# A change to a kernel

A Trainium2 kernel in Tile. Each change is traced through the code before it is run; then its result is given, and at the end why.

## The inputs

From the reference program:

~~~python
D_MODEL = 2048
BATCH = 1
SEQ = 256
DEPTH = 1
MLA_HEADS = 8
QK_NOPE = 128
QK_ROPE = 64
V_HEAD = 128
Q_LORA = 512
KV_LORA = 512
ROPE_THETA = 10000.0
Q_BLOCK = 128
GDN_HEADS = 8
GDN_DK = 128
GDN_DV = 128
CONV_WIDTH = 4
CHUNK = 64
GDN_QK = GDN_HEADS * GDN_DK
GDN_V = GDN_HEADS * GDN_DV
CONV_CH = 2 * GDN_QK + GDN_V
D_FF = ((8 * D_MODEL // 3 + 255) // 256) * 256
EPS = 1e-6
IN_SIZES = (Q_LORA, KV_LORA, QK_ROPE, GDN_QK, GDN_QK, GDN_V, GDN_V, GDN_HEADS, GDN_HEADS, 2 * D_MODEL)
IN_WIDTH = Q_LORA + KV_LORA + QK_ROPE + 2 * GDN_QK + 2 * GDN_V + 2 * GDN_HEADS + 2 * D_MODEL
N_MIXERS = 3
EXPAND = 2
D_INNER = EXPAND * D_MODEL
CHUNK_2 = 128
A_GROUPS = 8
A_GROUP_DIM = D_INNER // A_GROUPS
B_GROUPS = 8
B_GROUP_DIM = D_INNER // B_GROUPS
POOL_WINDOWS = (2, 4, 8, 16)
C_GROUPS = len(POOL_WINDOWS)
C_GROUP_DIM = D_INNER // C_GROUPS
_drawn_inputs = setup_inputs
def setup_inputs(seed=0):
    out = dict(first_inputs(seed))
    for name, value in second_inputs(seed + 1).items():
        if name != "x":
            out[name + "_2"] = value
    return out
def setup_inputs(seed=0):
    import zlib
    import numpy as np
    out = dict(_drawn_inputs(seed))
    spreads = {}
    factors = {'b_ada': 5.264,
     'norm_mix': 8.0,
     'norm_ffn': 8.0,
     'q_a_norm': 8.0,
     'kv_a_norm': 8.0,
     'gdn_norm': 8.0,
     'a_v_gain_2': 6.228}
    for name, (base, spread) in spreads.items():
        noise = np.random.default_rng([zlib.crc32(name.encode()), seed]).standard_normal(out[name].shape)
        drawn = base * np.exp(spread * noise) if base else spread * noise
        out[name] = jnp.asarray(drawn.astype(out[name].dtype))
    for name, factor in factors.items():
        out[name] = (out[name] * factor).astype(out[name].dtype)
    return out
~~~

## The kernel

This version passes the check below. Parts that the changes do not touch are left out, as marked.

~~~python
import math
from collections import deque
from contextlib import ExitStack
import numpy as np
import concourse.bass as bass
import concourse.tile as tile
from concourse import mybir
from concourse._compat import with_exitstack
F32 = mybir.dt.float32
F32R = mybir.dt.float32r
I32 = mybir.dt.int32
AF = mybir.ActivationFunctionType
ALU = mybir.AluOpType
AX = mybir.AxisListType
PSUM = bass.MemoryType.PSUM
P = 128
T = 256
NT = T // P
D = 2048
KD = D // P
DFF = 5632
DIN = 4096
H = 8
EPS = 1e-6
NB = 512
NW = 64
NW2 = 4
BACKLOG = 2.5
APART = 8 * (16 * P + 16)
C_C, C_NMIX, C_NFFN, C_QN, C_KVN, C_CONV, C_BS, C_BADA = 0, 16, 32, 48, 52, 56, 152, 160
N_COLS = 224
K_ID, K_ONES, K_SEL, K_U = 0, 128, 256, 258
K_STRICT, K_AMASK, K_LEV = K_U + 128, K_U + 256, K_U + 640
K_ROPE = K_LEV + 256
N_CONST = K_ROPE + 128
# ... lines 36 to 57 left out
def two_pi_parts():
    rest, parts = 2.0 * math.pi, []
    for _ in range(3):
        e = math.floor(math.log2(rest)) - 11
        part = math.floor(rest / 2.0 ** e) * 2.0 ** e
        parts.append(part)
        rest -= part
    return parts
class Pace:
    def __init__(self):
        self.t = {"PE": 0.0, "ACT": 0.0, "DVE": 0.0, "POOL": 0.0, "SP": 0.0, "DMA": 0.0, "DGE": 0.0}
        self.written, self.read, self.alias = {}, {}, {}
        self.end = 0.0
    def key(self, ap):
        n = ap.tensor.name
        return self.alias.get(n, n)
    def dma(self, queue, nbytes, reads, writes):
        start = self.start("DMA", self.t[queue], reads, writes)
        self.t[queue] = start + 0.05
        self.t["DGE"] = max(self.t["DGE"], start) + 0.48
        self.t["DMA"] = max(self.t["DMA"], self.t["DGE"] + 0.65)
        self.op("DMA", max(nbytes / 360e3, 0.06), reads, writes, 0.4)
    def op(self, eng, cost, reads, writes, after=0.0):
        end = self.start(eng, self.t[eng], reads, writes) + cost
        self.t[eng] = end
        end += after
        for a in reads:
            self.read.setdefault(self.key(a), {})[eng] = end
        for a in writes:
            self.written[self.key(a)] = end, eng
            self.read[self.key(a)] = {}
        self.end = max(self.end, end)
        return end
    def start(self, eng, start, reads, writes):
        w = [self.key(a) for a in writes]
        for k in [self.key(a) for a in reads] + w:
            end, by = self.written.get(k, (0.0, eng))
            if by != eng or eng in ("DVE", "ACT"):
                start = max(start, end)
        for k in w:
            for by, end in self.read.get(k, {}).items():
                if by != eng:
                    start = max(start, end)
        return start
class Paced:
    def __init__(self, engine, name, pace):
        self.engine, self.name, self.pace = engine, name, pace
    def __getattr__(self, what):
        fn = getattr(self.engine, what)
# ... lines 107 to 143 left out
def block_kernel(ctx, tc, A):
    nc = tc.nc
    pace = Pace()
# ... lines 147 to 149 left out
    cp = ctx.enter_context(tc.tile_pool(name="cp", bufs=1))
    sp = ctx.enter_context(tc.tile_pool(name="sp", bufs=1))
    wk = ctx.enter_context(tc.tile_pool(name="wk", bufs=1))
    first_phase = ExitStack()
    p1 = first_phase.enter_context(tc.tile_pool(name="p1", bufs=1))
    ps_g = ctx.enter_context(tc.tile_pool(name="ps_g", bufs=4, space=PSUM))
    ps_m = ctx.enter_context(tc.tile_pool(name="ps_m", bufs=4, space=PSUM))
    dr = ctx.enter_context(tc.tile_pool(name="dr", bufs=1, space=bass.MemoryType.DRAM))
    count = [0]
    second = []
    def name(s):
        count[0] += 1
        return f"{s}_{count[0]}"
    def wt(shape=(P, NB), dt=F32, s="w"):
        return wk.tile(list(shape), dt, tag="w", bufs=NW, name=name(s))
    def wt2(shape=(P, NB), dt=F32, s="w"):
        return second[0].tile(list(shape), dt, tag="w2", bufs=NW2, name=name(s))
    def small(n, s="s"):
        return cp.tile([P, n], F32, tag=f"small{n}", bufs=3 if n >= 64 else 10, name=name(s))
    def keep(shape, s, dt=F32):
        return cp.tile(list(shape), dt, tag=s, bufs=1, name=s)
    def bc(ap, n):
        return ap.unsqueeze(len(ap.shape)).broadcast_to(list(ap.shape) + [n])
    def mid(ap, n):
        return ap.unsqueeze(1).broadcast_to([ap.shape[0], n, ap.shape[1]])
    now = [0.0]
    banks_free = [0.0] * 4
    def mbank(shape=(P, NB)):
        assert banks_free
        banks_free.remove(min(banks_free))
        return ps_m.tile(list(shape), F32, tag="m", name=name("m"))
    def full(n=1):
        return sum(b <= now[0] for b in banks_free) < n
    def done(n=1):
        for _ in range(n):
            banks_free.append(pace.end)
    cols = keep([P, N_COLS], "cols")
    sync.dma_start(out=cols, in_=A["cols"])
    con = keep([P, N_CONST], "con")
# ... lines 189 to 193 left out
    zero = keep([P, NB], "zero")
# ... lines 195 to 200 left out
    def rsqrt(m, n, s="rs", iters=3):
        t = cp.tile([P, n], I32, tag=f"rsi{n}", bufs=3, name=name("rsi"))
        y = small(n, s)
        a = small(n, "rsa")
        dve.tensor_scalar(out=t, in0=m.bitcast(I32), scalar1=1, scalar2=None, op0=ALU.logical_shift_right)
        dve.tensor_scalar(out=y.bitcast(I32), in0=t, scalar1=-1, scalar2=0x5F3759DF, op0=ALU.mult, op1=ALU.add)
        for _ in range(iters):
            dve.scalar_tensor_tensor(out=a, in0=y, scalar=-0.5, in1=y, op0=ALU.mult, op1=ALU.mult)
            dve.tensor_tensor(out=a, in0=a, in1=m, op=ALU.mult)
            dve.scalar_tensor_tensor(out=y, in0=a, scalar=1.5, in1=y, op0=ALU.add, op1=ALU.mult)
        return y
    def tanh_half(x, out):
        act.activation(out=out, in_=x, func=AF.Tanh, scale=0.5)
    def copy(out, x):
        act.activation(out=out, in_=x, func=AF.Copy)
    def split(src, s, alloc=None):
        alloc = alloc or wt
        h, l = alloc((P, 4, P), F32R, s + "h"), alloc((P, 4, P), F32R, s + "l")
        copy(h, src)
        dve.tensor_tensor(out=l, in0=src, in1=h.bitcast(F32), op=ALU.subtract)
        return h, l
    def tpose4(nat, n=4):
        b = mbank((P, 4, P))
        for k in range(n):
            pe.transpose(b[:, k, :], nat[:, k * P:(k + 1) * P] if len(nat.shape) == 2 else nat[:, k, :], ident)
        return b
    stream = deque()
    loaded = deque()
    ready = deque()
    RAW, AHEAD = 6, 4
    rings = {}
    def ring(x, s, n):
        rings[s] = rings.get(s, -1) + 1
        pace.alias[x.tensor.name] = f"{s}{rings[s] % n}"
    def load():
        while stream and len(loaded) + sum(r[0] == "side" for r in ready) < RAW:
            src, shape, fn, on_pe = stream.popleft()
            raw = None
            if src is not None:
                raw = sp.tile([P] + shape, F32, tag="raw", bufs=RAW, name=name("raw"))
                ring(raw, "raw", RAW)
                sync.dma_start(out=raw, in_=src)
            loaded.append((raw, fn, on_pe))
    def process():
        load()
        while loaded:
            raw, fn, on_pe = loaded.popleft()
            if on_pe:
                ready.append(("side", raw, fn))
                continue
            if fn is not None:
                pace.end = 0.0
                fn(raw)
                load()
                continue
            h = sp.tile(list(raw.shape), F32R, tag="wh", bufs=AHEAD, name=name("wh"))
            l = sp.tile(list(raw.shape), F32R, tag="wl", bufs=AHEAD, name=name("wl"))
            ring(h, "wh", AHEAD)
            ring(l, "wl", AHEAD)
            copy(h, raw)
            dve.tensor_tensor(out=l, in0=raw, in1=h.bitcast(F32), op=ALU.subtract)
            ready.append((h, l))
            load()
            return
    def sides():
        while ready and ready[0][0] == "side":
            _, raw, fn = ready.popleft()
            pace.end = 0.0
            fn(raw)
            load()
    late = []
    active = []
    ready_at = {}
    def spawn(g, first=False):
        ready_at[id(g)] = pace.end
        active.insert(0 if first else len(active), g)
    def spawn_first(g):
        spawn(g, True)
    def chains(force=False):
        if force:
            events = list(ready_at.values()) + banks_free + [pace.t["DVE"] - BACKLOG]
            events = [e for e in events if e > now[0]]
            now[0] = max(pace.t["PE"], min(events) if events else now[0])
        else:
            now[0] = pace.t["PE"]
        ran = True
        while ran:
            ran = False
            for g in list(active):
                if ready_at.get(id(g), 0.0) > now[0] or pace.t["DVE"] > now[0] + BACKLOG:
                    continue
                pace.end = 0.0
                r = next(g, "done")
                if r == "done":
                    active.remove(g)
                    del ready_at[id(g)]
                elif r != "wait":
                    ready_at[id(g)] = pace.end
                    ran = True
    def tick(mm):
        sides()
        while sum(r[0] != "side" for r in ready) < AHEAD and (stream or loaded):
            n = len(stream) + len(loaded)
            process()
            if n == len(stream) + len(loaded):
                break
        sides()
        now_, late[:] = late[:], []
        h, l = ready.popleft()
        mm(h, l, 0)
        for f in now_:
            pace.end = 0.0
            f()
        chains()
        mm(h, l, 1)
        chains()
    def idle():
        now_, late[:] = late[:], []
        for f in now_:
            pace.end = 0.0
            f()
        chains(True)
    def until(cond):
        n = 0
        while not cond():
            idle()
            n += 1
            assert n < 4000
    def settle():
        until(lambda: not late and not active)
    def gemm(units, stat, then, width=NB, halves=None):
        banks = [ps_g.tile([P, width], F32, tag="g", name=name("g")) for _ in range(NT)]
        for b in banks:
            ring(b, "g", 4)
        halves = halves or range(2 * units)
        for n in halves:
            u, i = n // 2, n % 2 * 2
            until(lambda: stat[u] is not None and None not in stat[u] and (stat is not hT or n < hready[0]))
            def mm(h, l, k):
                for t in range(NT):
                    xh, xl = stat[u][t]
                    first, last = n == halves[0] and k == 0, n == halves[-1] and k == 1
                    pe.matmul(banks[t], xh[:, i + k, :], h[:, k, :], start=first, stop=False)
                    pe.matmul(banks[t], xh[:, i + k, :], l[:, k, :], start=False, stop=False)
                    pe.matmul(banks[t], xl[:, i + k, :], h[:, k, :], start=False, stop=last)
            tick(mm)
        late.append(lambda: then(banks))
    def to_stat(dst, t, nat, s, alloc=None):
        while full():
            yield "wait"
        b = tpose4(nat)
        yield 0.0
        dst[t] = split(b, s, alloc)
        done()
        yield 0.6
    w_m = A["w_in_m"]
    NFIRST = 12
    def weights(src, halves=None):
        return [(src[n // 2, n % 2], [2, src.shape[4]], None, False) for n in halves or range(2 * src.shape[0])]
    def first_weights(b, halves):
        return weights(A["w_in_s"] if b == "s" else w_m[b], halves)
    acc = {}
    def matvec(n, src, step, end):
        st = {}
        def begin(_):
            while not banks_free:
                chains(True)
            st["b"] = mbank((P, n))
            pe.matmul(st["b"], ident, zero[:, 0:n], start=True, stop=False)
        def product(i):
            def fn(raw):
                for g in range(4):
                    k, at = step(i, g)
                    pe.matmul(st["b"][32 * g:32 * g + 1, at:at + NB // 2], cact[:, k:k + 1], raw[:, g, :],
                              start=False, stop=i == len(src) - 1)
            return fn
        def go():
            yield 0.0
            r = wt((P, n), s="rows")
            copy(r, st["b"])
            done()
            yield 0.0
            yield from end(r)
        return ([(None, None, begin, True)] + [(s, [4, NB // 2], product(i), True) for i, s in enumerate(src)]
                + [(None, None, lambda _: spawn_first(go()), True)])
    def ada_first(part):
        if part < 2:
            return matvec(NB // 2, [A["w_ada0"][part, k].rearrange("p a b n -> p (a b) n") for k in range(KD // 2)],
                          lambda i, g: (2 * i + g // 2, 0), lambda r: first_h(part, r))
        return matvec(NB // 2, [A["w_ada1"][part - 2, k].rearrange("p a (b n) -> p (a b) n", b=2) for k in range(KD)],
                      lambda i, g: (i, 0), lambda r: first_h(part, r))
    def ada(chunk, after):
        src = A["w_ada"][chunk - 2]
        return matvec(NB, [src[j, k].rearrange("p (a b) -> p a b", a=4) for j in range(2) for k in range(KD)],
                      lambda i, g: (i % KD, i // KD * (NB // 2)), lambda r: after(chunk, r))
    def ada_late(chunk):
        acc = []
        def begin(_):
            for j in range(4):
                acc.append(wt(s="acc"))
                pool.memset(acc[j], 0.0)
                sync.dma_start(out=acc[j][0:1], in_=A["b_ada"][chunk:chunk + 1, j * NB:(j + 1) * NB])
        def step(j, k):
            def fn(raw):
                for i in range(2):
                    dve.scalar_tensor_tensor(out=acc[2 * j + i], in0=raw[:, i, :], scalar=cact[:, k:k + 1],
                                             in1=acc[2 * j + i], op0=ALU.mult, op1=ALU.add)
            return fn
        def go():
            out = []
            for j in range(4):
                while full():
                    yield "wait"
                b = mbank()
                pe.matmul(b, ones, acc[j], start=True, stop=True)
                yield 0.0
                r = wt(s="modrow")
                copy(r, b)
                done()
                out.append(r)
                yield 0.0
            rows[chunk] = out
        return ([(None, None, begin, False)]
                + [(A["w_ada"][chunk - 2, j, k].rearrange("p (a b) -> p a b", a=2), [2, NB], step(j, k), False)
                   for j in range(2) for k in range(KD)]
                + [(None, None, lambda _: spawn_first(go()), False)])
    rows = {}
    def mod_rows(chunk, r):
        sel = wt((P, 4, P), s="sel")
        dve.tensor_copy(sel, bc(ident[:, ::32], P))
        bias = [wt(s="bias") for _ in range(4)]
        for j in range(4):
            sync.dma_start(out=bias[j], in_=A["b_ada"][chunk:chunk + 1, j * NB:(j + 1) * NB].broadcast_to([P, NB]))
        yield 0.0
        for j in range(4):
            while full():
                yield "wait"
            b = mbank((P, 2, NB // 2))
            for i in range(2):
                pe.matmul(b[:, i, :], sel[:, 2 * (j % 2) + i, :], r[:, j // 2 * (NB // 2):(j // 2 + 1) * (NB // 2)],
                          start=True, stop=True)
            yield 0.0
            dve.tensor_tensor(out=bias[j], in0=b.rearrange("p a b -> p (a b)"), in1=bias[j], op=ALU.add)
            done()
            yield 0.0
            act.activation(out=bias[j], in_=bias[j], func=AF.Copy, scale=0.5)
        rows[chunk] = bias
    def mod_cols(chunk, r):
        while full():
            yield "wait"
# ... lines 451 to 454 left out
        yield 0.0
        o = keep([P, KD], f"mod{chunk}")
        at = C_BADA + (chunk - 1) * KD
        dve.tensor_tensor(out=o, in0=b.rearrange("p a b c -> p (a b c)"), in1=cols[:, at:at + KD], op=ALU.add)
        done()
        yield 0.1
        rows[chunk] = o
    def merge(main, side, upto):
        out, n = [], 0
        for i, e in enumerate(main):
            out.append(e)
            m = min(len(side), -(-(i + 1) * len(side) // upto))
            out += side[n:m]
            n = m
        return out + side[n:]
    first_blocks = ["s"] + list(range(NFIRST))
    FIRST_ORDER = ["s", 0, 1, 2, 3, 4, ("q", 0), 5, ("q", 1), 6, ("kv", 0), 7, ("kv", 2), 8, 9, 10, 11]
    SECOND_ORDER = [12, 13, ("q", 2), ("kv", 1), ("kv", 3), 14, 15, 16, 17]
    SLICES = [[0], [1], [2, 3], [4, 5], [6, 7]]
    start = ada_first(0)
    stream.extend(start)
    main = [[e for b in first_blocks for e in first_weights(b, s)] for s in SLICES[:4]]
    stream.extend(merge(main[0], ada_first(1), len(main[0]) - 4))
    for s in range(1, 4):
        stream.extend(merge(main[s], ada_first(s + 1), len(main[s]) - 4))
    m = []
    for b in FIRST_ORDER:
        m += weights(A["w_u" + b[0]][b[1]]) if isinstance(b, tuple) else first_weights(b, SLICES[4])
    for b in SECOND_ORDER:
        m += weights(A["w_u" + b[0]][b[1]] if isinstance(b, tuple) else w_m[b])
    for w in ("w_o_mla", "w_o_gdn"):
        m += [e for j in range(4) for e in weights(A[w][j])]
    stream.extend(merge(m, ada(3, mod_cols) + ada(4, mod_cols) + ada(2, mod_rows), len(m) - 4))
    stream.extend([e for j in range(4) for e in weights(A["w_o"][j])])
    stream.extend(merge([e for j in range(2 * DFF // NB) for e in weights(A["w_gate_up"][j])], ada_late(5), 160))
    stream.extend([e for j in range(4) for e in weights(A["w_down"][j])])
    stream.extend([e for j in range(24) for e in weights(A["a_w_in"][j])])
    stream.extend([e for j in range(4) for e in weights(A["a_w_out"][j])])
    cact = keep([P, KD], "cact")
    tanh_half(cols[:, C_C:C_C + KD], cact)
    dve.tensor_scalar(out=cact, in0=cact, scalar1=0.5, scalar2=0.5, op0=ALU.mult, op1=ALU.add)
    dve.tensor_tensor(out=cact, in0=cact, in1=cols[:, C_C:C_C + KD], op=ALU.mult)
    ssb = [mbank((P, 4, P)) for _ in range(NT)]
    for t in range(NT):
        tot = wt((P, 4, P), s="sq")
        act.activation(out=tot, in_=xT[0][t], func=AF.Square)
        for u in range(1, 4):
            sq = wt((P, 4, P), s="sq")
            act.activation(out=sq, in_=xT[u][t], func=AF.Square)
            dve.tensor_tensor(out=tot, in0=tot, in1=sq, op=ALU.add)
        pe.matmul(ssb[t].rearrange("p a b -> p (a b)"), ones, tot.rearrange("p a b -> p (a b)"), start=True, stop=True)
    ms = wt((P, NT, P), s="ms")
    for t in range(NT):
        dve.tensor_reduce(out=ms[:, t, :], in_=ssb[t].rearrange("p k t -> p t k"), axis=AX.X, op=ALU.add)
    done(NT)
    dve.tensor_scalar(out=ms, in0=ms, scalar1=1.0 / D, scalar2=EPS, op0=ALU.mult, op1=ALU.add)
    rsb = wt((P, NT, P), s="rsb")
    tmp = wt((P, NT, P), s="tmp")
# ... lines 513 to 517 left out
    def scale_x(u):
        for t in range(NT):
            dve.tensor_tensor(out=xT[u][t], in0=xT[u][t], in1=mid(rsb[:, t, :], 4), op=ALU.mult)
    hT = [None] * 4
    hready = [0]
    def first_h(part, r):
        n = 2 if part < 2 else 4
        u = max(part - 1, 0)
        k0 = 2 if part == 1 else 0
        at = 4 * u + k0
        while full():
# ... lines 529 to 560 left out
            yield 0.0
        for t in range(NT):
            dve.tensor_tensor(out=hT[u][t][1][:, s], in0=xT[u][t][:, s], in1=hT[u][t][0][:, s].bitcast(F32),
                              op=ALU.subtract)
        hready[0] = 2 * u + 2 if part else 1
        yield 0.0
    load()
    for _ in start:
        raw, fn, _ = loaded.popleft()
        fn(raw)
        load()
    scale_x(0)
    until(lambda: hready[0])
    act.dma_start(out=con[:, K_U:], in_=A["const"][:, K_U:])
    pos = keep([P, NT], "pos", I32)
    act.dma_start(out=pos, in_=A["positions"])
    gnorm = keep([P, P], "gnorm")
    act.dma_start(out=gnorm, in_=A["gdn_norm"].broadcast_to([P, P]))
    headv = keep([P, 16], "headv")
    act.dma_start(out=headv, in_=A["headv"].broadcast_to([P, 16]))
    rope = keep([P, NT, 64], "rope")
    parts = two_pi_parts()
    def rope_tables():
        posf = small(NT, "posf")
        dve.tensor_copy(posf, pos)
        for t in range(NT):
            ang = small(64, "ang")
            q = small(64, "q")
            qh = small(64, "qh")
            r = rope[:, t, :]
            big = 1.5 * 2.0 ** 23
            dve.tensor_scalar(out=ang, in0=con[:, K_ROPE:K_ROPE + 64], scalar1=posf[:, t:t + 1], scalar2=None,
                              op0=ALU.mult)
            dve.scalar_tensor_tensor(out=q, in0=ang, scalar=1.0 / (2.0 * math.pi),
                                     in1=con[:, K_ROPE + 64:K_ROPE + 128], op0=ALU.mult, op1=ALU.add)
            dve.tensor_scalar(out=q, in0=q, scalar1=big, scalar2=None, op0=ALU.add)
            dve.tensor_scalar(out=q, in0=q, scalar1=big, scalar2=None, op0=ALU.subtract)
            dve.tensor_scalar(out=qh, in0=q, scalar1=big * 4096.0, scalar2=None, op0=ALU.add)
            dve.tensor_scalar(out=qh, in0=qh, scalar1=big * 4096.0, scalar2=None, op0=ALU.subtract)
            dve.tensor_tensor(out=q, in0=q, in1=qh, op=ALU.subtract)
            yield 1.0
            x = ang
            for part in parts:
                for m in (qh, q):
                    dve.scalar_tensor_tensor(out=r, in0=m, scalar=-part, in1=x, op0=ALU.mult, op1=ALU.add)
                    x = r
            dve.scalar_tensor_tensor(out=r, in0=con[:, K_ROPE + 64:K_ROPE + 128], scalar=2.0 * math.pi, in1=r,
                                     op0=ALU.mult, op1=ALU.add)
            dve.tensor_scalar(out=r, in0=r, scalar1=math.pi, scalar2=-math.pi, op0=ALU.min, op1=ALU.max)
            yield 1.0
        act.activation(out=rope, in_=rope, func=AF.Sin)
        yield 0.0
    def rotate(out, x, t, heads):
        sin = mid(rope[:, t, 0:32], heads)
        cos = mid(rope[:, t, 32:64], heads)
        x1, x2 = x[:, :, 0:32], x[:, :, 32:64]
        for o, a, b, op in ((out[:, :, 0:32], x1, x2, ALU.subtract), (out[:, :, 32:64], x2, x1, ALU.add)):
            tmp = wt((P, heads, 32), s="rt")
            dve.tensor_tensor(out=o, in0=a, in1=cos, op=ALU.mult)
            dve.tensor_tensor(out=tmp, in0=b, in1=sin, op=ALU.mult)
            dve.tensor_tensor(out=o, in0=o, in1=tmp, op=op)
            yield 1.0 if heads > 1 else 0.3
    def spread(ap):
        return bass.AP(tensor=ap.tensor, offset=ap.offset, ap=[[P, P], [APART, 4], [1, P]])
    def blocks16(ap):
        return bass.AP(tensor=ap.tensor, offset=ap.offset, ap=[[16 * P + 16, 32], [P, 16], [1, 16]])
    part = {}
    dblk = {}
    for g in range(4):
        for n in "mt":
            dblk[g, n] = dr.tile([4, APART], F32, name=f"dblk{n}{g}")
            act.dma_start(out=spread(dblk[g, n]), in_=zero.rearrange("p (a b) -> p a b", a=4))
    def partial(b, s):
        width = 80 if b == "s" else NB
        def then(banks):
            for t in range(NT):
                if s == 0:
                    part[b, t] = wt((P, width), s="part")
                    copy(part[b, t], banks[t])
                else:
                    dve.tensor_tensor(out=part[b, t], in0=part[b, t], in1=banks[t], op=ALU.add)
        gemm(4, hT, then, width=width, halves=SLICES[s])
    def last_quarter(b, then):
        def go(banks):
            for t in range(NT):
                dve.tensor_tensor(out=part[b, t], in0=part[b, t], in1=banks[t], op=ALU.add)
            then([part[b, t] for t in range(NT)])
        gemm(4, hT, go, width=80 if b == "s" else NB, halves=SLICES[4])
    spawn(rope_tables())
    for s in range(4):
        for i, b in enumerate(first_blocks):
            partial(b, s)
            if i == 1 and s:
                scale_x(s)
    smallp = keep([P, NT, 80], "smallp")
    kpT = [None] * NT
    def k_pe():
        for t in range(NT):
            kp = wt((P, 2, 64), s="kp")
            yield from rotate(kp[:, 0:1, :], smallp[:, t, 0:64].unsqueeze(1), t, 1)
            dve.tensor_copy(kp[:, 1, :], kp[:, 0, :])
            yield 0.1
            while full():
                yield "wait"
            b = mbank((P, P))
            pe.transpose(b, kp.rearrange("p a b -> p (a b)"), ident)
            yield 0.0
            k_ = keep([P, P], f"kpT{t}")
            copy(k_, b)
            done()
            kpT[t] = k_
            yield 0.0
    beta = keep([P, NT, H], "beta")
    beta_h = keep([P, NT, H], "beta_h")
    gcum = keep([P, NT, H], "gcum")
    expg = keep([P, NT, H], "expg")
    gl = keep([P, NT, H], "gl")
    gates_done = []
    def delta_gates():
# ... lines 680 to 707 left out
    def small_done(nat):
        for t in range(NT):
            dve.tensor_copy(smallp[:, t, :], nat[t])
        spawn(delta_gates())
        spawn(k_pe())
# ... lines 713 to 767 left out
    def spill(tiles, s):
        d = dr.tile([len(tiles), P, NB], F32, name=f"spill_{s}")
        for i, x in enumerate(tiles):
            sync.dma_start(out=d[i], in_=x)
        def back():
            out = [wt(s=s) for _ in tiles]
            for i, x in enumerate(out):
                sync.dma_start(out=x, in_=d[i])
            return out
        return back
# ... lines 778 to 806 left out
    def solve16(half):
        bl, tm, tt = inv[half][:3]
        for i in range(1, 16):
            dve.tensor_tensor(out=tt[:, 0:i, 0:i], in0=tm[:, 0:i, 0:i].rearrange("p j c -> p c j"),
                              in1=bl[:, i, 0:i].unsqueeze(1).broadcast_to([64, i, i]), op=ALU.mult)
            dve.tensor_reduce(out=tm[:, i, 0:i], in_=tt[:, 0:i, 0:i], axis=AX.X, op=ALU.add, negate=True)
            if i == 11:
                yield 1.8
        dve.tensor_copy(tt, tm.rearrange("p a b -> p b a"))
        yield 0.2
        inv[half].append("solved")
    small_cache = {}
    quarters = []
    FLIGHT = 2
    def bc_small(tile3, hs):
        key = (id(tile3), hs.start)
        if key not in small_cache:
            s = cp.tile([P, NT, 2], F32, tag="scol", bufs=14, name=name("scol"))
            dve.tensor_copy(s, tile3[:, :, hs])
            small_cache[key] = s
        return bc(small_cache[key].rearrange("p a b -> p (a b)"), P)
    def flat(x):
        return x.rearrange("p a b c -> p (a b) c")
    def gdn(nat, g):
# ... lines 831 to 913 left out
        rq = cp.tile([P, 4], F32, tag="rq", bufs=4, name=name("rq"))
# ... lines 915 to 923 left out
        L = wt(F4, s="L")
# ... lines 925 to 927 left out
        ld = dr.tile([4, APART], F32, name=f"ld{g}")
# ... lines 929 to 940 left out
        if q == 0:
            inv[half] = [p1.tile([64, 16, 16], F32, tag=f"inv{i}", bufs=1, name=name("inv")) for i in range(3)]
# ... lines 943 to 945 left out
        while half not in inv:
# ... lines 947 to 951 left out
        def masked(lev):
            o = wt(F4, s="Lb")
            dve.tensor_tensor(out=o, in0=L, in1=mid(con[:, K_LEV + lev * P:K_LEV + (lev + 1) * P], 4), op=ALU.mult)
            return o
# ... lines 956 to 966 left out
        for src, dst, n in ((tt, Dm, "m"), (tm, Dt, "t")):
            sync.dma_start(out=blocks16(dblk[g, n]), in_=src[32 * q:32 * q + 32])
        yield 0.0
        for src, dst, n in ((tt, Dm, "m"), (tm, Dt, "t")):
            sync.dma_start(out=dst, in_=spread(dblk[g, n]))
        yield 0.0
        for lev in range(2):
            while full():
                yield "wait"
            X = mbank(F4)
# ... lines 977 to 987 left out
            Y = mbank(F4)
            for s in range(4):
                pe.matmul(Y[:, s, :], Dt[:, s, :], Xs[:, s, :], start=True, stop=True)
            Z = mbank(F4)
# ... lines 992 to 1001 left out
        X = mbank((P, 4, hh))
# ... lines 1003 to 1011 left out
        Y = mbank((P, 4, hh))
# ... lines 1013 to 1018 left out
        while g not in vb or full(2):
# ... lines 1020 to 1036 left out
        S = mbank((P, 2, P))
# ... lines 1038 to 1080 left out
        while half not in zz:
# ... lines 1082 to 1098 left out
    scale = float(192 ** -0.5)
    amask = con[:, K_AMASK:K_AMASK + 3 * P]
    def mla_natural(banks, r, s):
        out = []
        for t in range(NT):
            nat = wt(s=s)
            act.activation(out=nat, in_=banks[t], func=AF.Copy, scale=r[:, t:t + 1])
            out.append(nat)
        return out
    def transposed(nat, s, out):
        for t in range(NT):
            while full():
                yield "wait"
            b = tpose4(nat[t])
            yield 0.0
            o = wt((P, 4, P), s=s)
            copy(o, b)
            done()
            out.append(o)
            yield 0.0
    def q_pe(nat):
        for t in range(NT):
            r = wt(s="qpr")
            yield from rotate(r.rearrange("p (h d) -> p h d", h=H), nat[t].rearrange("p (h d) -> p h d", h=H), t, H)
            o = []
            while full():
                yield "wait"
            b = tpose4(r)
            yield 0.0
            o = wt((P, 4, P), s="qpT")
            copy(o, b)
            done()
            qpT[t] = o
            yield 0.0
    heads = {}
    def attention(hb):
        hi = [wt((P, 4, P), F32R, "yah") for _ in range(NT)]
        lo = [wt((P, 4, P), F32R, "yal") for _ in range(NT)]
        for i in range(4):
            h = 4 * hb + i
            r0 = 64 * (h % 2)
            while (full() or None in qpT or None in kpT or len(heads["q", hb]) < 2 or len(heads["k", hb]) < 2
                   or ("v", hb) not in heads):
                yield "wait"
# ... lines 1143 to 1191 left out
    def z_block(half):
        def then(nat):
            def go():
                tiles = []
                for t in range(NT):
                    th = wt((P, 4, P), s="zth")
                    tanh_half(nat[t], th.rearrange("p a b -> p (a b)"))
                    yield 0.0
                    o = wt((P, 4, P), s="zz")
                    dve.scalar_tensor_tensor(out=o.rearrange("p a b -> p (a b)"),
                                             in0=th.rearrange("p a b -> p (a b)"),
                                             scalar=1.0, in1=nat[t], op0=ALU.add, op1=ALU.mult)
                    dve.tensor_tensor(out=o, in0=o, in1=mid(gnorm, 4), op=ALU.mult)
                    tiles.append(o.rearrange("p a b -> p (a b)"))
                    yield 1.2
                zz[half] = spill(tiles, f"z{half}")
                yield 0.0
            spawn(go())
        return then
    def gate_a(j):
        def then(nat):
            for t in range(NT):
                tanh_half(nat[t], nat[t])
                ma[j, t] = nat[t]
        return then
    def q_block(hb):
        def then(banks):
            heads["q", hb] = []
            spawn(transposed(mla_natural(banks, lora_r["cq"], "qn"), "qnT", heads["q", hb]))
        return then
    def k_block(hb):
        def then(banks):
            heads["k", hb] = []
            spawn(transposed(mla_natural(banks, lora_r["ck"], "kn"), "knT", heads["k", hb]))
        return then
    def v_block(hb):
        def then(banks):
            heads["v", hb] = mla_natural(banks, lora_r["ck"], "va")
            spawn(attention(hb))
        return then
# ... lines 1232 to 1248 left out
    def up_block(b):
        x, s = (cqT, "cq") if b[0] == "q" else (ckT, "ck")
        until(lambda: s in lora_r)
        gemm(1, x, thens[b])
# ... lines 1253 to 1257 left out
    def gate_b(into, j):
        def then(banks):
            for t in range(NT):
                into[j, t] = wt(s="gate")
                tanh_half(banks[t], into[j, t])
        return then
# ... lines 1264 to 1268 left out
    def out_a(j):
        def then(banks):
            for t in range(NT):
                dve.scalar_tensor_tensor(out=ma[j, t], in0=ma[j, t], scalar=1.0, in1=banks[t],
                                         op0=ALU.add, op1=ALU.mult)
        return then
# ... lines 1275 to 1277 left out
    def out_b(j):
        def then(banks):
            for t in range(NT):
                dve.scalar_tensor_tensor(out=gb[j, t], in0=gb[j, t], scalar=1.0, in1=banks[t],
                                         op0=ALU.add, op1=ALU.mult)
                dve.tensor_tensor(out=gb[j, t], in0=gb[j, t], in1=ma[j, t], op=ALU.add)
                spawn_first(to_stat(mixT[j], t, gb[j, t], "mix"))
        return then
    for j in range(4):
        gemm(2, ybT, out_b(j))
    x1d = dr.tile([4, NT, P, NB], F32, name="x1d")
# ... lines 1289 to 1291 left out
    def x1_block(j, xin):
        def then(banks):
            for t in range(NT):
                tmp = wt(s="gm")
                dve.tensor_tensor(out=tmp, in0=banks[t], in1=rows[2][j], op=ALU.mult)
                dve.tensor_tensor(out=xin[t], in0=xin[t], in1=tmp, op=ALU.add)
                act.activation(out=tmp, in_=xin[t], func=AF.Square, accum_out=ssn[:, t, j:j + 1])
                spawn_first(go(t))
        def go(t):
            while full():
                yield "wait"
            b = tpose4(xin[t])
            sync.dma_start(out=x1d[j, t], in_=xin[t])
            yield 0.0
            o = wt((P, 4, P), s="x1T")
            copy(o, b)
            done()
            x1T[j][t] = o
            yield 0.0
# ... lines 1311 to 1321 left out
    def rms_cols(ss3, n=D):
        tot = small(NT, "tot")
        dve.tensor_reduce(out=tot, in_=ss3, axis=AX.X, op=ALU.add)
        dve.tensor_scalar(out=tot, in0=tot, scalar1=1.0 / n, scalar2=EPS, op0=ALU.mult, op1=ALU.add)
        return tot
# ... lines 1327 to 1348 left out
    second.append(ctx.enter_context(tc.tile_pool(name="wk2", bufs=1)))
    NF = DFF // NB
    aT = [[None] * NT for _ in range(NF)]
    sg = {}
    def gate_ff(j):
        def then(banks):
            for t in range(NT):
                sg[j, t] = wt(s="sg")
                act.activation(out=sg[j, t], in_=banks[t], func=AF.Silu)
        return then
    def up_ff(j):
        def then(banks):
            for t in range(NT):
                dve.tensor_tensor(out=sg[j, t], in0=sg[j, t], in1=banks[t], op=ALU.mult)
                spawn(to_stat(aT[j], t, sg[j, t], "aT", wt2 if 2 * j + t < 2 else wt))
        return then
# ... lines 1365 to 1369 left out
    yd = dr.tile([4, NT, P, NB], F32, name="yd")
    gT = [[None] * NT for _ in range(4)]
    def x2_block(j, x1, fn, an):
        def then(banks):
            for t in range(NT):
                tmp = wt(s="gd")
                dve.tensor_tensor(out=tmp, in0=banks[t], in1=rows[5][j], op=ALU.mult)
                dve.tensor_tensor(out=tmp, in0=tmp, in1=x1[t], op=ALU.add)
                spawn(go(t, tmp))
        def go(t, tmp):
            y = wt(s="y3")
            dve.tensor_tensor(out=y, in0=tmp, in1=fn, op=ALU.mult)
            ya_ = wt(s="y3a")
            dve.tensor_tensor(out=ya_, in0=y, in1=an, op=ALU.mult)
            yield 1.2
            act.activation(out=tmp, in_=tmp, func=AF.Square, accum_out=ssx[:, t, j:j + 1])
            act.activation(out=x1[t], in_=y, func=AF.Square, accum_out=ssy[:, t, j:j + 1])
            sync.dma_start(out=yd[j, t], in_=y)
            yield from to_stat(gT[j], t, ya_, "gT")
# ... lines 1389 to 1394 left out
        fn, an = wt(s="fn"), wt(s="an")
# ... lines 1396 to 1405 left out
    def norms():
        dve.tensor_copy(r3, rsqrt(rms_cols(ssx), NT, "rx"))
        m3 = small(NT, "m3")
        dve.tensor_reduce(out=m3, in_=ssy, axis=AX.X, op=ALU.add)
        dve.tensor_tensor(out=m3, in0=m3, in1=r3, op=ALU.mult)
        dve.tensor_tensor(out=m3, in0=m3, in1=r3, op=ALU.mult)
        dve.tensor_scalar(out=m3, in0=m3, scalar1=1.0 / D, scalar2=EPS, op0=ALU.mult, op1=ALU.add)
        dve.tensor_tensor(out=rg, in0=rsqrt(m3, NT, "rh"), in1=r3, op=ALU.mult)
    ssv = keep([P, NT, 8], "ssv")
    vn = {}
    def v_gm(g):
        def then(banks):
            if g == 0:
                norms()
            for t in range(NT):
                vn[g, t] = wt(s="vn")
                act.activation(out=vn[g, t], in_=banks[t], func=AF.Gelu_apprx_tanh, scale=rg[:, t:t + 1])
            for t in range(NT):
                sq = wt(s="vsq")
                act.activation(out=sq, in_=vn[g, t], func=AF.Square, accum_out=ssv[:, t, g:g + 1])
        return then
# ... lines 1427 to 1449 left out
    def u_gm(g):
        def then(banks):
            us = []
            for t in range(NT):
                us.append(wt(s="u"))
                act.activation(out=us[t], in_=banks[t], func=AF.Gelu_apprx_tanh, scale=rg[:, t:t + 1])
            def go():
                for t in range(NT):
                    while (g, t) not in sv:
                        yield "wait"
                    dve.scalar_tensor_tensor(out=sv[g, t], in0=sv[g, t], scalar=cols[:, C_BS + g:C_BS + g + 1],
                                             in1=us[t], op0=ALU.add, op1=ALU.mult)
                    yield 0.6
            spawn(go())
        return then
    def gate_gm(g):
        def then(banks):
            ss = []
            for t in range(NT):
                ss.append(wt(s="sg"))
                act.activation(out=ss[t], in_=banks[t], func=AF.Silu, scale=rg[:, t:t + 1])
            def go(t):
                dve.tensor_tensor(out=sv[g, t], in0=sv[g, t], in1=ss[t], op=ALU.mult)
                yield 0.6
                yield from to_stat(yT[g], t, sv[g, t], "yT")
            for t in range(NT):
                spawn(go(t))
# ... lines 1477 to 1485 left out
    xo = {}
    def o_block(j, yr, fn):
        def then(banks):
            for t in range(NT):
                o = yr[t]
                dve.scalar_tensor_tensor(out=o, in0=o, scalar=r3[:, t:t + 1], in1=banks[t], op0=ALU.mult, op1=ALU.add)
                sq = wt(s="osq")
                act.activation(out=sq, in_=o, func=AF.Square, accum_out=sso[:, t, j:j + 1])
                xo[j, t] = wt(s="xo")
                dve.tensor_tensor(out=xo[j, t], in0=o, in1=fn, op=ALU.mult)
        return then
    for j in range(4):
        fn = wt(s="fn2")
# ... lines 1499 to 1514 left out
    def units(w, nb=NB):
        k, n = w.shape
        return w.reshape(k // (4 * P), 2, 2, P, n // nb, nb).transpose(4, 0, 1, 3, 2, 5)
    def col(v):
        return v.reshape(-1, P).T
# ... lines 1520 to 1568 left out
def kernel(**inputs):
# ... lines 1570 to 1573 left out
    for n, a in prepare(inputs).items():
        a = np.ascontiguousarray(a)
        arrays[f"in_{n}"] = a
        aps[n] = nc.dram_tensor(f"in_{n}", a.shape, mybir.dt.from_np(a.dtype), kind="ExternalInput").ap()
    aps["out"] = nc.dram_tensor("out_0", (NT, P, D), F32, kind="ExternalOutput").ap()
# ... lines 1579 to 1583 left out
~~~

## The check

Each version is built for the chip and then run in the instruction-level simulator with its race detector on. The run must end, and the outputs must be finite and agree with the reference within bounds. A version can fail by a data race, a semaphore race, a deadlock, NaN or inf, wrong values, a read of memory that it has not written, or a refusal by the build. The simulator fills memory that was never written with NaN and refuses most reads of bytes that still belong to an earlier tile. Tile gives a tile its slot at its first write; tiles of one tag take their slots in the order in which the code first writes them, while other ready work may be reordered; a deadlock over slots is found when the kernel is built.

## Change 1, to the kernel above

~~~diff
--- before.py
+++ after.py
@@ -233,21 +233,18 @@
         rings[s] = rings.get(s, -1) + 1
         pace.alias[x.tensor.name] = f"{s}{rings[s] % n}"
     def load():
-        while stream and len(loaded) + sum(r[0] == "side" for r in ready) < RAW:
-            src, shape, fn, on_pe = stream.popleft()
+        while stream and len(loaded) < RAW:
+            src, shape, fn = stream.popleft()
             raw = None
             if src is not None:
                 raw = sp.tile([P] + shape, F32, tag="raw", bufs=RAW, name=name("raw"))
                 ring(raw, "raw", RAW)
                 sync.dma_start(out=raw, in_=src)
-            loaded.append((raw, fn, on_pe))
+            loaded.append((raw, fn))
     def process():
         load()
         while loaded:
-            raw, fn, on_pe = loaded.popleft()
-            if on_pe:
-                ready.append(("side", raw, fn))
-                continue
+            raw, fn = loaded.popleft()
             if fn is not None:
                 pace.end = 0.0
                 fn(raw)
@@ -262,12 +259,6 @@
             ready.append((h, l))
             load()
             return
-    def sides():
-        while ready and ready[0][0] == "side":
-            _, raw, fn = ready.popleft()
-            pace.end = 0.0
-            fn(raw)
-            load()
     late = []
     active = []
     ready_at = {}
@@ -298,13 +289,8 @@
                     ready_at[id(g)] = pace.end
                     ran = True
     def tick(mm):
-        sides()
-        while sum(r[0] != "side" for r in ready) < AHEAD and (stream or loaded):
-            n = len(stream) + len(loaded)
+        while len(ready) < AHEAD and (stream or loaded):
             process()
-            if n == len(stream) + len(loaded):
-                break
-        sides()
         now_, late[:] = late[:], []
         h, l = ready.popleft()
         mm(h, l, 0)
@@ -353,10 +339,14 @@
         dst[t] = split(b, s, alloc)
         done()
         yield 0.6
+    def spread(ap):
+        return bass.AP(tensor=ap.tensor, offset=ap.offset, ap=[[P, P], [APART, 4], [1, P]])
+    def blocks16(ap):
+        return bass.AP(tensor=ap.tensor, offset=ap.offset, ap=[[16 * P + 16, 32], [P, 16], [1, 16]])
     w_m = A["w_in_m"]
     NFIRST = 12
     def weights(src, halves=None):
-        return [(src[n // 2, n % 2], [2, src.shape[4]], None, False) for n in halves or range(2 * src.shape[0])]
+        return [(src[n // 2, n % 2], [2, src.shape[4]], None) for n in halves or range(2 * src.shape[0])]
     def first_weights(b, halves):
         return weights(A["w_in_s"] if b == "s" else w_m[b], halves)
     acc = {}
@@ -381,8 +371,8 @@
             done()
             yield 0.0
             yield from end(r)
-        return ([(None, None, begin, True)] + [(s, [4, NB // 2], product(i), True) for i, s in enumerate(src)]
-                + [(None, None, lambda _: spawn_first(go()), True)])
+        return ([(None, None, begin)] + [(s, [4, NB // 2], product(i)) for i, s in enumerate(src)]
+                + [(None, None, lambda _: spawn_first(go()))])
     def ada_first(part):
         if part < 2:
             return matvec(NB // 2, [A["w_ada0"][part, k].rearrange("p a b n -> p (a b) n") for k in range(KD // 2)],
@@ -420,10 +410,10 @@
                 out.append(r)
                 yield 0.0
             rows[chunk] = out
-        return ([(None, None, begin, False)]
-                + [(A["w_ada"][chunk - 2, j, k].rearrange("p (a b) -> p a b", a=2), [2, NB], step(j, k), False)
+        return ([(None, None, begin)]
+                + [(A["w_ada"][chunk - 2, j, k].rearrange("p (a b) -> p a b", a=2), [2, NB], step(j, k))
                    for j in range(2) for k in range(KD)]
-                + [(None, None, lambda _: spawn_first(go()), False)])
+                + [(None, None, lambda _: spawn_first(go()))])
     rows = {}
     def mod_rows(chunk, r):
         sel = wt((P, 4, P), s="sel")
@@ -470,13 +460,22 @@
     first_blocks = ["s"] + list(range(NFIRST))
     FIRST_ORDER = ["s", 0, 1, 2, 3, 4, ("q", 0), 5, ("q", 1), 6, ("kv", 0), 7, ("kv", 2), 8, 9, 10, 11]
     SECOND_ORDER = [12, 13, ("q", 2), ("kv", 1), ("kv", 3), 14, 15, 16, 17]
+    pos = keep([P, NT], "pos", I32)
+    gnorm = keep([P, P], "gnorm")
+    headv = keep([P, 16], "headv")
+    dblk = {(g, n): dr.tile([4, APART], F32, name=f"dblk{n}{g}") for g in range(4) for n in "mt"}
+    others = [(con[:, K_U:], A["const"][:, K_U:]), (pos, A["positions"]),
+              (gnorm, A["gdn_norm"].broadcast_to([P, P])), (headv, A["headv"].broadcast_to([P, 16]))]
+    others += [(spread(d), zero.rearrange("p (a b) -> p a b", a=4)) for d in dblk.values()]
+    others = [(None, None, lambda _, x=x: sync.dma_start(out=x[0], in_=x[1])) for x in others]
+    others.append((None, None, lambda _: spawn(rope_tables())))
     SLICES = [[0], [1], [2, 3], [4, 5], [6, 7]]
     start = ada_first(0)
     stream.extend(start)
     main = [[e for b in first_blocks for e in first_weights(b, s)] for s in SLICES[:4]]
     stream.extend(merge(main[0], ada_first(1), len(main[0]) - 4))
     for s in range(1, 4):
-        stream.extend(merge(main[s], ada_first(s + 1), len(main[s]) - 4))
+        stream.extend(merge(main[s], ada_first(s + 1) + (others if s == 2 else []), len(main[s]) - 4))
     m = []
     for b in FIRST_ORDER:
         m += weights(A["w_u" + b[0]][b[1]]) if isinstance(b, tuple) else first_weights(b, SLICES[4])
@@ -494,6 +493,12 @@
     tanh_half(cols[:, C_C:C_C + KD], cact)
     dve.tensor_scalar(out=cact, in0=cact, scalar1=0.5, scalar2=0.5, op0=ALU.mult, op1=ALU.add)
     dve.tensor_tensor(out=cact, in0=cact, in1=cols[:, C_C:C_C + KD], op=ALU.mult)
+    def firsts(n):
+        for _ in range(n):
+            load()
+            raw, fn = loaded.popleft()
+            fn(raw)
+        load()
     ssb = [mbank((P, 4, P)) for _ in range(NT)]
     for t in range(NT):
         tot = wt((P, 4, P), s="sq")
@@ -503,6 +508,7 @@
             act.activation(out=sq, in_=xT[u][t], func=AF.Square)
             dve.tensor_tensor(out=tot, in0=tot, in1=sq, op=ALU.add)
         pe.matmul(ssb[t].rearrange("p a b -> p (a b)"), ones, tot.rearrange("p a b -> p (a b)"), start=True, stop=True)
+        firsts(2 + t)
     ms = wt((P, NT, P), s="ms")
     for t in range(NT):
         dve.tensor_reduce(out=ms[:, t, :], in_=ssb[t].rearrange("p k t -> p t k"), axis=AX.X, op=ALU.add)
@@ -564,22 +570,12 @@
                               op=ALU.subtract)
         hready[0] = 2 * u + 2 if part else 1
         yield 0.0
-    load()
-    for _ in start:
-        raw, fn, _ = loaded.popleft()
-        fn(raw)
-        load()
+    firsts(len(start) - 5)
     scale_x(0)
     until(lambda: hready[0])
-    act.dma_start(out=con[:, K_U:], in_=A["const"][:, K_U:])
-    pos = keep([P, NT], "pos", I32)
-    act.dma_start(out=pos, in_=A["positions"])
-    gnorm = keep([P, P], "gnorm")
-    act.dma_start(out=gnorm, in_=A["gdn_norm"].broadcast_to([P, P]))
-    headv = keep([P, 16], "headv")
-    act.dma_start(out=headv, in_=A["headv"].broadcast_to([P, 16]))
     rope = keep([P, NT, 64], "rope")
     parts = two_pi_parts()
+    rope_done = []
     def rope_tables():
         posf = small(NT, "posf")
         dve.tensor_copy(posf, pos)
@@ -610,6 +606,7 @@
             yield 1.0
         act.activation(out=rope, in_=rope, func=AF.Sin)
         yield 0.0
+        rope_done.append(1)
     def rotate(out, x, t, heads):
         sin = mid(rope[:, t, 0:32], heads)
         cos = mid(rope[:, t, 32:64], heads)
@@ -620,16 +617,7 @@
             dve.tensor_tensor(out=tmp, in0=b, in1=sin, op=ALU.mult)
             dve.tensor_tensor(out=o, in0=o, in1=tmp, op=op)
             yield 1.0 if heads > 1 else 0.3
-    def spread(ap):
-        return bass.AP(tensor=ap.tensor, offset=ap.offset, ap=[[P, P], [APART, 4], [1, P]])
-    def blocks16(ap):
-        return bass.AP(tensor=ap.tensor, offset=ap.offset, ap=[[16 * P + 16, 32], [P, 16], [1, 16]])
     part = {}
-    dblk = {}
-    for g in range(4):
-        for n in "mt":
-            dblk[g, n] = dr.tile([4, APART], F32, name=f"dblk{n}{g}")
-            act.dma_start(out=spread(dblk[g, n]), in_=zero.rearrange("p (a b) -> p a b", a=4))
     def partial(b, s):
         width = 80 if b == "s" else NB
         def then(banks):
@@ -646,7 +634,6 @@
                 dve.tensor_tensor(out=part[b, t], in0=part[b, t], in1=banks[t], op=ALU.add)
             then([part[b, t] for t in range(NT)])
         gemm(4, hT, go, width=80 if b == "s" else NB, halves=SLICES[4])
-    spawn(rope_tables())
     for s in range(4):
         for i, b in enumerate(first_blocks):
             partial(b, s)
@@ -655,6 +642,8 @@
     smallp = keep([P, NT, 80], "smallp")
     kpT = [None] * NT
     def k_pe():
+        while not rope_done:
+            yield "wait"
         for t in range(NT):
             kp = wt((P, 2, 64), s="kp")
             yield from rotate(kp[:, 0:1, :], smallp[:, t, 0:64].unsqueeze(1), t, 1)
@@ -1117,6 +1106,8 @@
             out.append(o)
             yield 0.0
     def q_pe(nat):
+        while not rope_done:
+            yield "wait"
         for t in range(NT):
             r = wt(s="qpr")
             yield from rotate(r.rearrange("p (h d) -> p h d", h=H), nat[t].rearrange("p (h d) -> p h d", h=H), t, H)
~~~

### Trace

1. Hunks in order.
   - `load`/`process`: the `on_pe` field goes, and every `fn` entry runs when popped. Touches tag "raw" (6 slots).
   - `sides` is removed, and `tick` fills `ready` to 4 without it (tags "wh", "wl", 4 slots).
   - `spread` and `blocks16` move up. `weights`, `matvec` and `ada_late` give 3-tuples.
   - `pos`, `gnorm`, `headv` and `dblk` are made earlier. Their DMAs, with `con[:, K_U:]`, become 12 `others` entries on `sync`, plus one that spawns `rope_tables`, all merged into slice 2.
   - `firsts(n)`: the first matvec is split 2 + 3 around the `ssb` matmuls, the rest after (tag "m", 4 banks).
   - `act.dma_start` calls and the early spawn are removed. `rope_done` gates `k_pe` and `q_pe`.

2. Tuple arity. `load` unpacks `src, shape, fn`. Producers: `weights` gives `(..., [2, src.shape[4]], None)`; `matvec` gives begin, products and end as triples; `ada_late` and `others` likewise. `merge` does not unpack. All printed producers and consumers agree.

3. Does `firsts` consume exactly the first matvec? `ada_first(0)` has 1 begin, KD // 2 = 8 products and 1 end, so 10 entries. The calls pop 2, 3 and `len(start) - 5` = 5, which is 10. Every popped entry has a `fn`. The last call ends with `load()`, leaving `loaded` headed by a weight entry as the old loop did.

4. Operands of the early products. `begin` reads `ident` and `zero`; `product` reads `cact`, whose three writing lines stand above `def firsts`. Setup of `ident` and `zero` is partly left out, but the `ssb` phase already follows it. `first_h` is named only inside lambdas that a generator calls; entry 10 does the spawning, after `def first_h`, and no `chains` call runs earlier unless `begin` finds no bank.

5. Banks in that phase. `banks_free` starts with 4 entries; two go to `ssb`, so `begin` finds 2 and takes one. First writes of tag "m" go `ssb[0]`, matvec bank, `ssb[1]`: three live tiles in four slots. A `start=True` clears only its own bank's bits, as the Trainium skill's PSUM page states, and the tiles lie in different banks. So an `ssb[1]` matmul between matvec products cannot clear the open sum.

6. Slots of "raw". At most 6 entries sit in `loaded`. `process` pops one, issues its reads (PE products, the `dve` steps of `ada_late`, or `copy` and `subtract`), then calls `load()`. A seventh tile's DMA therefore follows, in code order, every reader of the tile whose slot it takes. The old count of waiting sides is no longer needed because no side waits. No cycle arises here.

7. Slots of "wh"/"wl". In steady state `ready` has 3, `process` adds the fourth, one is popped and used by `mm(h, l, 0)` and `mm(h, l, 1)`. The next tick's tile needs that popped slot, whose matmuls are already issued. Can `tick` spin? `process` either appends one pair or empties `loaded`, ending when stream and `loaded` are both empty. Closed.

8. Products now run up to about four units sooner. Could `first_h` read `xT[u]` before `scale_x(u)`? Its visible tail reads `xT[u][t][:, s]`.
   - Slice 1: 13 units, 18 side entries spread to upto = 9, so the end entry lies after unit 8 and is met when unit 9 is processed, at about tick 6. `scale_x(1)` comes after block i = 1, that is after tick 1. Order holds.
   - Slice 2: 26 units, 18 + 13 = 31 sides, upto 22. The 18th side is reached at main index 12 (ceil(13·31/22) = 19), processed at about tick 10; `scale_x(2)` comes after 4 ticks. Order holds.
   - Slice 3: 18 sides over 22, so the end is near index 20 and `scale_x(3)` after 4 ticks. Holds.
   - Part 0 and part 1 use `xT[0]`; `scale_x(0)` stands before the first `until`.

9. Can the wait on `hready` hang? Slice 1 needs part 1 finished. Its end entry lies within main[0] by index 8, with 4 units following, so it has been popped before slice 0's last tick. `until` then drives the generator by `idle`. The other slices leave the same 4-unit tail.

10. The moved loads: who reads before slice 2?
   - `con[:, K_U:]`: printed readers are `amask`, the level masks and `rope_tables`, all later. `first_h` is partly hidden, but part 0 already finished before the old load, so part 0 did not need that range, and the later parts likely do not either.
   - `pos` is read only in `rope_tables`, spawned by the entry after its load.
   - `gnorm` is read in `z_block`; `headv` is not read in the printed lines, and `delta_gates` is hidden but spawned from `small_done`, after all four slices.
   - `dblk` is overwritten through `blocks16` and read in the `dst`/`spread` line of `gdn`, after the slices. The zero fill and the later block write are now both on `sync`. The Trainium skill's DMA page says two DMAs through one queue are not ordered, so this rests on the tile dependency, which Tile tracks through the same `dblk` tile; both accesses use APs on that tile's own tensor.

11. Late binding and APs. `lambda _, x=x:` fixes each pair. `rope_tables` is resolved when called, during slice 2, after its `def`. `spread(d)` keeps the tensor and offset it had before: last element 3·16512 + 127·128 + 127 = 65919, inside 66048. Source and destination are both 128×4×128.

12. `rope_done`. `rope` is written in `rope_tables`, which now runs in slices 2 and 3. `k_pe` and `q_pe` begin with `while not rope_done: yield "wait"`, before any tile or bank is taken, so they hold nothing while waiting. The append follows the Sin activation, so reads of `rope` come after its writes in code. The spawn entry is popped by the end of slice 2, so the flag cannot stay empty.

13. Small tags. `posf` is held through t = 1 in "small2" (10 slots). Could ten other `small(2)` tiles be taken first? Printed users are rms statistics after the slices; 26 ticks of slice 3 lie between, while the generator needs five or six resumes. Hidden `lora` runs later. "small64" takes six tiles in three slots, each t's trio dead before the next is written.

14. Later matvecs (`ada(3)`, `ada(4)`, `ada(2)`) open banks a few units earlier. `begin` loops on `chains(True)` until a bank is free; the old version also did so inside `tick` before `late` ran. `mod_rows` holds six "w" tiles a little earlier against 64 slots. The full live count rests partly on left-out lines (`gdn`, `attention`), so it cannot be formed; the shift is small.

15. Weighing: no printed line gives a read before its write, a lost accumulator or a wait with nothing to meet it. The riskiest new access is the read of `rope` by `rotate`, now loaded late, closed by `while not rope_done`. Next is `first_h` on `xT[u]`, closed by the tick counts of step 8. The residue is slot pressure in "w" under altered pacing. A pass is forecast.

Verdict before the run: it passes the check (chance of passing: 87 in 100).

### Result

The version passed the check.

## Why change 1 passed

A near version read memory that it had not written, or went out of bounds:

~~~text
RuntimeError: Attempt to read data for sbuf tensor rope_234 (id: 51) accessed memory that's uninitialized
~~~

From that version to this one:

~~~diff
--- before.py
+++ after.py
@@ -469,4 +469,5 @@
     others += [(spread(d), zero.rearrange("p (a b) -> p a b", a=4)) for d in dblk.values()]
     others = [(None, None, lambda _, x=x: sync.dma_start(out=x[0], in_=x[1])) for x in others]
+    others.append((None, None, lambda _: spawn(rope_tables())))
     SLICES = [[0], [1], [2, 3], [4, 5], [6, 7]]
     start = ada_first(0)
@@ -575,4 +576,5 @@
     rope = keep([P, NT, 64], "rope")
     parts = two_pi_parts()
+    rope_done = []
     def rope_tables():
         posf = small(NT, "posf")
@@ -605,4 +607,5 @@
         act.activation(out=rope, in_=rope, func=AF.Sin)
         yield 0.0
+        rope_done.append(1)
     def rotate(out, x, t, heads):
         sin = mid(rope[:, t, 0:32], heads)
@@ -637,8 +640,9 @@
             if i == 1 and s:
                 scale_x(s)
-    spawn(rope_tables())
     smallp = keep([P, NT, 80], "smallp")
     kpT = [None] * NT
     def k_pe():
+        while not rope_done:
+            yield "wait"
         for t in range(NT):
             kp = wt((P, 2, 64), s="kp")
@@ -1103,4 +1107,6 @@
             yield 0.0
     def q_pe(nat):
+        while not rope_done:
+            yield "wait"
         for t in range(NT):
             r = wt(s="qpr")
~~~

The weak place is `rope`, which `rotate` reads from generators whose turns follow the modelled `pace`, not the source order. Change 1 moves the load of `pos` and of `con[:, K_U:]` into slice 2, so `rope_tables` must start later too.

The near version spawned it only after the four slices, at `spawn(rope_tables())` just above `smallp`. `k_pe` is spawned by `small_done` and had no gate. `rope_tables` makes five yields, and its `ready_at` can hold it back while another generator takes its turn. The read was then emitted before the write. The message names `rope_234` as uninitialized; the reader is likely `k_pe`, though the message does not name it.

The rule comes from the code and the message: Tile orders a read only behind writes already emitted, so a generator must not emit its read first. Here `rope_done.append(1)` follows the Sin activation, and `while not rope_done: yield "wait"` opens `k_pe` and `q_pe`. The spawn, now placed after its loads in `others`, lets slice 3's 26 ticks pass before any reader is spawned. Whether the earlier spawn or the gate alone would do is not run. In the kernel before the change, the spawn ahead of all slices gave the same protection by distance.

On a chip. No chip run of this version is shown, and a pass in the simulator leaves that open.

The trace in hindsight. The forecast was right. Steps 12 and 15 decided it: they name the `rope` read and the gate that the near version lacked.

Step 12 is false in one clause, "so they hold nothing while waiting": `q_pe(nat)` carries its `NT` = 2 `nat` tiles through the wait and reads them after it. `k_pe` carries no such tile: its input `smallp` is kept. The error does not alter the verdict.

Recounting confirms 10 first entries, 31 sides over 22 with the 18th at index 12, the 65919 bound and six "w" tiles in `mod_rows`.

Steps 4, 10, 13 and 14 rested partly on left-out lines. The pass settles the "w" pressure left open in step 14, since a deadlock over slots is found when the kernel is built, and, for the simulator, the `dblk` order in step 10.

To carry over. When a change delays the spawn of a generator that fills a shared tile, check that every generator reading that tile waits on a flag set after the last write is emitted, because paced turns do not keep spawn order.
